# A change to a kernel

A Trainium2 kernel in raw Bass. Each change is traced through the code before it is run; then its result is given, and at the end why.

## The inputs

From the reference program:

~~~python
D_MODEL = 2048
BATCH = 1
SEQ = 512
DEPTH = 1
HEAD_DIM = 128
HEADS_PER_GROUP = 4
DILATED_GROUPS = ((128, 1), (512, 4), (2048, 16))
N_ATTN_HEADS = HEADS_PER_GROUP * len(DILATED_GROUPS)
ATTN_WIDTH = N_ATTN_HEADS * HEAD_DIM
ATTN_OUT_WIDTH = HEADS_PER_GROUP * HEAD_DIM
ATTN_BLOCK = 128
ROPE_THETA = 10000.0
CONV_CHANNELS = D_MODEL // 2
CONV_WIDTH = 31
N_BRANCHES = 2
IN_SPLITS = [ATTN_WIDTH, 2 * ATTN_WIDTH, 3 * ATTN_WIDTH, 3 * ATTN_WIDTH + 2 * CONV_CHANNELS]
IN_COLS = 3 * ATTN_WIDTH + 2 * CONV_CHANNELS + N_BRANCHES * D_MODEL
PEER_HEADS = 8
PEER_N_KEYS = 128
PEER_N_EXPERTS = PEER_N_KEYS * PEER_N_KEYS
PEER_QUERY_DIM = 256
PEER_HALF = PEER_QUERY_DIM // 2
PEER_TOPK = 16
PEER_CHUNK = 128
NORM_EPS = 1e-6
MASK_VALUE = -1e30
kernel_name = 'hybrid_dilated_conformer_peer_block'
_drawn_inputs = setup_inputs
def setup_inputs(seed: int = 0) -> dict:
    key = jax.random.key(seed)
    ks = jax.random.split(key, 20)
    f32 = jnp.float32
    D = D_MODEL
    nrm = lambda k, shape, scale: jax.random.normal(k, shape, f32) * scale
    return {
        'x': nrm(ks[0], (BATCH, SEQ, D), 1.0),
        'c': nrm(ks[1], (BATCH, D), 1.0),
        'positions': (jnp.arange(SEQ, dtype=jnp.int32)[None, :]
                      + jax.random.randint(ks[2], (BATCH, 1), 0, 4096, dtype=jnp.int32)),
        'ada_w': nrm(ks[3], (DEPTH, D, 6 * D), 0.5 * D ** -0.5),
        'ada_b': nrm(ks[4], (DEPTH, 6 * D), 0.01),
        'norm_gains': 1.0 + nrm(ks[5], (DEPTH, 4, D), 0.05),
        'w_in': nrm(ks[6], (DEPTH, D, IN_COLS), D ** -0.5),
        'w_attn_o': nrm(ks[7], (DEPTH, ATTN_OUT_WIDTH, D), ATTN_OUT_WIDTH ** -0.5),
        'conv_w': nrm(ks[8], (DEPTH, CONV_WIDTH, 1, CONV_CHANNELS), CONV_WIDTH ** -0.5),
        'conv_b': nrm(ks[9], (DEPTH, CONV_CHANNELS), 0.01),
        'conv_ln_g': 1.0 + nrm(ks[10], (DEPTH, CONV_CHANNELS), 0.05),
        'conv_ln_b': nrm(ks[11], (DEPTH, CONV_CHANNELS), 0.01),
        'w_conv_o': nrm(ks[12], (DEPTH, CONV_CHANNELS, D), CONV_CHANNELS ** -0.5),
        'w_out': nrm(ks[13], (DEPTH, D, D), D ** -0.5),
        'peer_w_q': nrm(ks[14], (DEPTH, D, PEER_HEADS * PEER_QUERY_DIM), D ** -0.5),
        'peer_sub_keys': nrm(ks[15], (DEPTH, PEER_HEADS, 2, PEER_N_KEYS, PEER_HALF), PEER_HALF ** -0.5),
        'peer_down': nrm(ks[16], (DEPTH, PEER_N_EXPERTS, D), D ** -0.5),
        'peer_up': nrm(ks[17], (DEPTH, PEER_N_EXPERTS, D), (PEER_HEADS * PEER_TOPK) ** -0.5),
    }
def setup_inputs(seed=0):
    import zlib
    import numpy as np
    out = dict(_drawn_inputs(seed))
    spreads = {}
    factors = {'conv_ln_b': 3.607}
    for name, (base, spread) in spreads.items():
        noise = np.random.default_rng([zlib.crc32(name.encode()), seed]).standard_normal(out[name].shape)
        drawn = base * np.exp(spread * noise) if base else spread * noise
        out[name] = __import__('jax').numpy.asarray(drawn.astype(out[name].dtype))
    for name, factor in factors.items():
        out[name] = (out[name] * factor).astype(out[name].dtype)
    return out
~~~

## The kernel

This version passes the check below. Parts that the changes do not touch are left out, as marked.

~~~python
import concourse.bass as bass
from concourse import mybir
from contextlib import ExitStack
import itertools
D = 2048
S = 512
P = 128
DH = 128
HG = 4
NG = 3
DILATIONS = (1, 4, 16)
AW = NG * HG * DH
CC = D // 2
# ... lines 14 to 17 left out
KT = D // P
TT = S // P
NT = 512
# ... lines 21 to 45 left out
S_ADAB = S_C + KT
S_GAIN = S_ADAB + 6 * KT
S_CB = S_GAIN + 4 * KT
# ... lines 49 to 112 left out
def low_counts():
    on_dve = {(2, 2), (2, 3), (3, 0), (3, 1)}
    for g in range(NG):
        on_dve |= {(5 + 3 * g, 2), (5 + 3 * g, 3), (6 + 3 * g, 0), (6 + 3 * g, 1), (6 + 3 * g, 2)}
    count, n = {}, [0, 0]
    for chunk in itertools.product(range(13), range(4)):
        n[chunk in on_dve] += 1
# ... lines 120 to 125 stand in the diff
    def did(self, ins):
        ins.then_inc(self.sem, 1)
        self.n += 1
        return self.n
    def seen(self, value):
        self.eng.wait_ge(self.sem, value)
    def link(self, ins):
        self.seen(self.did(ins))
def block_kernel(nc, x, ada_w, w_in, w_attn_o, w_conv_o, w_out, w_q, down, up, keysT, pos, small, const, out):
# ... lines 135 to 142 left out
    with ctx:
        def sem(name):
            return ctx.enter_context(nc.semaphore(name))
# ... lines 146 to 148 left out
        back = ctx.enter_context(nc.sbuf_tensor("back", [P, 24528], fp32))
        psum = ctx.enter_context(nc.psum_tensor("psum", [P, 8 * 512], fp32))
        ps = psum[:, :].rearrange("p (b n) -> p b n", b=8)
        KB = 256
        def view(kb, *dims):
            size = 1
            for d in dims:
                size *= d
            where, start = (front, int(kb * KB)) if kb < FRONT else (back, int(kb * KB) - FRONT * KB)
            a = where[:, start:start + size]
            if len(dims) == 2:
                return a.rearrange("p (a b) -> p a b", a=dims[0])
            if len(dims) == 3:
                return a.rearrange("p (a b c) -> p a b c", a=dims[0], b=dims[1])
            return a
        def parts(name, kb, a, b):
            t = nc.alloc_sbuf_tensor_at(name, [P, a * b], fp32r, offset=front_start + kb * 1024)
            return t[:, :].rearrange("p (a b) -> p a b", a=a)
        w_low = parts("w_low", 0, 16, NT)
        x_high = parts("x_high", 32, KT, S)
        x_low = parts("x_low", 64, KT, S)
        w_high = parts("w_high", 96, 8, NT)
        wl = [w_low[:, 4 * s:4 * s + 4, :] for s in range(4)]
        wh = [w_high[:, 4 * s:4 * s + 4, :] for s in range(2)]
        ring = [view(8 * s, 4, NT) for s in range(4)]
        first_ada = [view(kb, 4, NT) for kb in (169, 177, 185, 152)]
        first_sum = [view(144 + 2 * j, NT) for j in range(2)]
        junk0 = view(32, D)
        xt = view(112, TT, D)
        sig = view(112, HG, S)
        sm = [view(112 + 4 * b, TT, 2 * P) for b in range(2)]
        probT = [view(120 + 4 * b, TT * 2, P) for b in range(2)]
# ... lines 181 to 186 stand in the diff
        cosT = view(161, S)
        sinT = view(163, S)
        rt1 = view(165, S)
        rt2 = view(167, S)
        ln_std = view(165, S)
# ... lines 192 to 199 left out
        csil = view(201.5, KT)
        colA = view(201.6, KT)
        colB = view(201.7, KT)
        modc = view(201.8, 4, KT)
# ... lines 204 to 222 left out
        gain = sml[:, S_GAIN:S_GAIN + 4 * KT].rearrange("p (g k) -> p g k", g=4)
        adab = sml[:, S_ADAB:S_ADAB + 6 * KT].rearrange("p (g k) -> p g k", g=6)
        tring = [view(8 * s, 4, NT) for s in range(3)]
        x_row = [view(8 * s, D) for s in range(3)]
        hT = view(32, KT, S)
        mixT = view(112, KT, S)
        ada_ring = [view(64 + 8 * s, D) for s in range(4)]
        acc = [view(169 + 8 * s, D) for s in range(2)]
        sgc = view(185, HG, S)
        sqt = view(185, HG, S - P)
        keys = [view(104, KT, P), view(169, KT, P)]
        sc = [view(kb, KT, P) for kb in (169, 144, 152, 160)]
        row = view(191, S - P)
        h2r = view(177, D)
        diag = view(24, 32, 32)
        g3r = view(28, NT)
        zs = view(30, NT)
        d_row = [view(kb, D) for kb in D_KB]
        u_row = [view(kb, D) for kb in U_KB]
# ... lines 242 to 261 left out
        scr_o = nc.dram_tensor("attn_parts", [NG, S, OW], fp32, kind="Internal").ap()
        consts_in = sem("consts_in")
        pos_in = sem("pos_in")
        x_in = [sem(f"x_in{t}") for t in range(TT)]
        ada_in = [sem(f"ada_in{s}") for s in range(4)]
# ... lines 267 to 272 stand in the diff
        h_high = sem("h_high")
        csil_ready = sem("csil_ready")
        xn_ready = sem("xn_ready")
        std_ready = sem("std_ready")
        xT_done = sem("xT_done")
# ... lines 278 to 284 left out
        glu_ready = sem("glu_ready")
        rope_ready = sem("rope_ready")
# ... lines 287 to 290 left out
        p_ready = sem("p_ready")
        z_ready = sem("z_ready")
        pT_done = sem("pT_done")
        pT_ready = sem("pT_ready")
        pv_done = sem("pv_done")
# ... lines 296 to 320 left out
        adaT_done = sem("adaT_done")
        modc_ready = sem("modc_ready")
# ... lines 323 to 354 left out
        def _(sp):
            def ada_load(q):
                for i in range(4):
                    for j in range(2):
                        n = 8 * q + 2 * i + j
                        if n >= 4:
                            sp.wait_ge(ada_used, n - 3)
                        c0 = (1 - j) * D + q * NT
                        nc.sync.dma_start(first_ada[n % 4], ada_w[i * NT:(i + 1) * NT, c0:c0 + NT]
                                          .rearrange("(k p) c -> p k c", p=P)).then_inc(ada_in[n % 4], 16)
# ... lines 365 to 370 stand in the diff
                        sp.wait_ge(w_used, 3 * (G - 1) + s + 1)
# ... lines 372 to 377 stand in the diff
            w_load(GLU0, 1)
            w_load(GLU0 + CC + NT, 2)
            w_load(GLU0 + NT, 3)
            for g in range(NG):
                for part in range(3):
                    w_load(g * NT + part * AW, 4 + 3 * g + part)
            at = 0
            def put(dst, src):
                nonlocal at
                if at >= 3:
                    whole, value = ENDS[at - 3]
                    sp.wait_ge(g_done if whole else t_used, value)
                nc.sync.dma_start(dst[at % 3], src).then_inc(t_in[at % 3], 16)
                at += 1
            def rows(w, r0, n, c0):
                put([r[:, 0:n // P, :] for r in tring], w[r0:r0 + n, c0:c0 + NT].rearrange("(k p) c -> p k c", p=P))
            def stores(J):
                sp.wait_ge(out_ready, J + 1)
                r0 = 32 * J
                for c in range(4):
                    nc.sync.dma_start(out[r0:r0 + 32, c * NT:(c + 1) * NT], zs[32 * c:32 * c + 32, :]).then_inc(out_stored, 16)
# ... lines 399 to 406 left out
            sp.wait_ge(proj_done, 52)
            nc.sync.dma_start(keys[0].rearrange("p k c -> p (k c)"), keysT).then_inc(keys_in, 16)
            for c, (t0, n) in enumerate(TAIL):
                for cg in range(4):
                    for s in range(4):
                        rows(w_in, s * NT, NT, GATE0 + cg * NT)
                        behind(c)
                    for s in range(4):
                        rows(w_in, s * NT, NT, GATE0 + D + cg * NT)
                        behind(c)
                    for s in range(2):
                        rows(w_attn_o, s * 2 * P, 2 * P, cg * NT)
                        behind(c)
                    for s in range(2):
                        rows(w_conv_o, s * NT, NT, cg * NT)
                        behind(c)
                if c == 1:
                    sp.wait_ge(routed, 4)
                    nc.sync.dma_start(keys[1].rearrange("p k c -> p (k c)"), keysT).then_inc(keys_in, 16)
                for i in range(4):
                    for s in range(4):
                        rows(w_out, s * NT, NT, i * NT)
# ... lines 429 to 432 left out
                for i in range(4):
                    for s in range(4):
                        rows(w_q, s * NT, NT, i * NT)
# ... lines 436 to 438 left out
            sp.wait_ge(out_stored, 64 * GROUPS)
        @block.gpsimd
        def _(pool):
            def low(G, s):
                pool.wait_ge(w_high_done, 4 * G + s + 1)
# ... lines 444 to 447 left out
                    pool.wait_ge(h_high, k + 1)
                    nc.gpsimd.tensor_tensor(x_low[:, k, :], h_tmp[k % 2], x_high[:, k, :].bitcast(fp32),
                                            ALU.subtract).then_inc(hT_ready, 1)
            for G in range(1, 13):
                for s in range(4):
# ... lines 453 to 462 stand in the diff
                nc.gpsimd.indirect_dma_start(
# ... lines 464 to 470 stand in the diff
                    if i % 128 < 32 and i % 8 == 0:
                        pool.wait_ge(routed, 4 * (i // 128) + i % 128 // 8 + 1)
                    if prev is not None:
                        pool.wait_ge(dots_done, prev + 1)
                    if i == WIDE:
# ... lines 476 to 478 left out
                if b >= 0:
                    s, _, prev = U_SLOT[b]
                    if prev is not None:
# ... lines 482 to 486 left out
        def _(pe):
# ... lines 488 to 496 left out
            def columns(bank, at, sums, count):
                for k in range(count):
                    ins = mm(ps[:, bank, at + k:at + k + 1], sums[:, k * P:(k + 1) * P], ones[:, 0:1], True, True)
                return ins
# ... lines 501 to 504 left out
            def split_ready(G, s):
                pe.wait_ge(w_low_dve if (G, s) in LOW_ON_DVE else w_low_done, LOW_COUNT[G, s])
            def project_chunk(G, half, s):
                split_ready(G, s)
                for m in range(4):
                    cols = slice(m * P, (m + 1) * P)
                    for k in range(4):
                        ins = product(ps[:, 4 * half + m, :], wh[s % 2][:, k, cols], wl[s][:, k, cols],
                                      x_high[:, 4 * s + k, :], x_low[:, 4 * s + k, :],
                                      s == 0 and k == 0, s == 3 and k == 3)
                    if s == 3:
# ... lines 516 to 524 stand in the diff
                    for t in range(TT):
                        for k in range(4):
                            ins = product(ps[:, 4 * half + t, :], tokens(x_high, 4 * s + k, t), tokens(x_low, 4 * s + k, t),
                                          wh[s % 2][:, k, :], wl[s][:, k, :],
                                          s == 0 and k == 0, s == 3 and k == 3)
# ... lines 530 to 534 left out
            for q in range(4):
# ... lines 536 to 540 left out
                columns(3, 0, first_sum[0], 4)
                columns(3, 4, first_sum[1], 4).then_inc(modT_done, 1)
# ... lines 543 to 548 left out
            pe.wait_ge(glu_ready, 4)
            project(3, 0)
            for g, dil in enumerate(DILATIONS):
                if g == 0:
                    pe.wait_ge(sig_ready, 8)
                project(4 + 3 * g, 1)
                if g == 0:
# ... lines 556 to 561 stand in the diff
                    return x_[:, k, :].rearrange("p (l r) -> p r l", r=TT)[:, t, :]
                project_tokens(6 + 3 * g, 1, tokens)
                pe.wait_ge(rope_ready, 8 * g + 8)
                def scores(h):
                    H = HG * g + h
# ... lines 567 to 576 left out
                def turn(h):
# ... lines 578 to 584 left out
                    for b in range(TT):
                        for half in ((0, 1) if g == 0 and b else (1,)):
                            ins = nc.tensor.transpose(T_[:, 2 * b + half, :], sm[h % 2][:, b, half * P:(half + 1) * P], ident)
                    ins.then_inc(pT_done, 1)
                def values(h):
# ... lines 590 to 599 left out
                    ins.then_inc(pv_done, 1)
# ... lines 601 to 619 left out
            def attention_turned(t):
                pe.wait_ge(og_used, HG * NG * (t + 1))
                if t >= 2:
                    pe.wait_ge(attnT_ready, t - 1)
                for h in range(HG):
# ... lines 625 to 638 stand in the diff
                                 modc[:, 3, 4 * c + kb:4 * c + kb + 1].to_broadcast([P, 32]), ident, True, True)
                ins.then_inc(g3_done, 1)
            def h2_quarter(J, i):
                if i or J:
                    pe.wait_ge(h2r_ready, 4 * J + i)
# ... lines 644 to 652 left out
            def weighted_rows(b):
# ... lines 654 to 659 left out
                for c in range(4):
                    ins = mm(ps[32 * c:32 * c + 32, 4 + J % 2, :], diag[:, b % 32, :],
                             u_row[s][:, c * NT:(c + 1) * NT], b % 32 == 0, b % 32 == 31)
# ... lines 663 to 667 left out
            def x2_rows(J):
                pe.wait_ge(zstd_ready, J + 1)
                for kb in range(4):
                    for c in range(4):
                        ins = mm(ps[32 * c:32 * c + 32, 7, kb * P:(kb + 1) * P],
                                 mixT[:, 4 * c + kb, 32 * J:32 * J + 32], ident, True, True)
# ... lines 674 to 699 left out
            def tail(c):
                t0, n = TAIL[c]
                tok = slice(t0, t0 + n)
                def group(chunks, per, src, place, free, base, between=None):
                    for s in range(chunks):
                        r = tring[chunk_in()]
                        for m in range(4):
                            if s == 0 and free is not None:
# ... lines 708 to 715 left out
                        if s == 0 and between is not None:
# ... lines 717 to 724 left out
                for cg in range(4):
# ... lines 726 to 738 left out
                        pe.wait_ge(attnT_ready, 1 if c == 0 else TT)
                    group(2, 2, attnT, plain, act_took, ATOOK[c, "gc", cg])
                    if cg == 0:
                        pe.wait_ge(convT_ready, CO)
                    group(2, 4, cv, plain, dve_took, VTOOK[c, "ao", cg])
# ... lines 744 to 751 stand in the diff
                            pe.wait_ge(act_took, ATOOK[c, "out", i])
                            squares(sqt, 4, i == 1, False).then_inc(sqs_used, 1)
                    if i == 0:
                        pe.wait_ge(mix_ready, 16 * (c + 1))
                        group(4, 4, mixT, mix_at, dve_took, VTOOK[c, "co", 3], before)
                    else:
                        group(4, 4, mixT, mix_at, act_took, ATOOK[c, "out", i - 1], before)
                    if c == 0 and i == 0:
                        modulation_columns(3)
# ... lines 761 to 775 left out
                pe.wait_ge(h2_ready, KT * (c + 1))
# ... lines 777 to 792 left out
        def _(act):
# ... lines 794 to 801 left out
            A(csil, sml[:, S_C:S_C + KT], ACT.Silu).then_inc(csil_ready, 1)
            for t in range(TT):
                act.wait_ge(x_in[t], 16)
                st.link(A(junk0, xt[:, t, :], ACT.Square, accum_out=ssq[:, t:t + 1]))
            A(std[:, 0:TT], ssq[:, 0:TT], ACT.Sqrt, scale=1.0 / D, bias=eps).then_inc(std_ready, 1)
# ... lines 807 to 809 left out
            def first_high(G, s):
                act.wait_ge(w_in_sem[s], 16 * (G + 1))
                if G or s > 1:
                    if s == 1:
                        act.wait_ge(proj_done, 4 * G)
                    else:
                        act.wait_ge(w_used, 3 * G + (0, 0, 1, 2)[s])
                A(wh[s % 2], ring[s], ACT.Copy).then_inc(w_high_done, 1)
            for q in range(4):
                first_high(0, q)
                act.wait_ge(ab_ready, q + 1)
                for k in range(4 * q, 4 * q + 4):
# ... lines 822 to 824 left out
                    st.link(A(h_tmp[k % 2], ps[:, k % 3, :], ACT.Identity, scale=colA[:, k:k + 1], bias=colB[:, k:k + 1]))
                    A(x_high[:, k, :], h_tmp[k % 2], ACT.Copy).then_inc(h_high, 1)
            for i in range(2):
                first_high(2 * i + 1, 0)
                for m in range(4):
                    act.wait_ge(proj_done, 8 * i + m + 1)
                    if i:
                        act.wait_ge(glu_ready, m + 1)
# ... lines 833 to 841 left out
            for g in range(NG):
# ... lines 843 to 846 left out
                for t in range(TT):
                    act.wait_ge(proj_done, 16 + 12 * g + 8 + t + 1)
                    if g:
                        act.wait_ge(pv_done, HG * g)
# ... lines 851 to 858 left out
                for h in range(HG):
                    H = HG * g + h
                    act.wait_ge(pT_done, H + 1)
                    if H >= 2:
                        act.wait_ge(pv_done, H - 1)
# ... lines 864 to 871 left out
                    act.wait_ge(pv_done, H + 1)
# ... lines 873 to 876 left out
                act.wait_ge(z_ready, HG * (g + 1))
# ... lines 878 to 880 left out
                if more:
                    first_high(7 + 3 * g, 2)
                    first_high(7 + 3 * g, 3)
                    for G in (8 + 3 * g, 9 + 3 * g):
                        for s in range(4):
                            first_high(G, s)
# ... lines 887 to 910 left out
            def h2_quarters(J):
                for i in range(4):
# ... lines 913 to 915 left out
                    A(h2r[:, i * NT:(i + 1) * NT], ps[:, 7, :], ACT.Copy).then_inc(h2r_ready, 1)
# ... lines 917 to 931 left out
            def z_std(J):
                act.wait_ge(zss_done, J + 1)
                A(zq[:, 1:2], ps[:, 7, 0:1], ACT.Sqrt, scale=1.0 / D, bias=eps).then_inc(zstd_ready, 1)
# ... lines 935 to 962 left out
            def tail(c):
                t0, n = TAIL[c]
                tok = slice(t0, t0 + n)
# ... lines 966 to 998 left out
                A(row[:, 0:n], ps[:, 6, 0:n], ACT.Sqrt, scale=1.0 / D, bias=eps).then_inc(std2_ready, 1)
# ... lines 1000 to 1006 left out
                A(row[:, 0:n], ps[:, 6, 0:n], ACT.Sqrt, scale=1.0 / D, bias=eps).then_inc(std2_ready, 1)
                for k in range(KT):
                    act.wait_ge(h2n_ready, 4 * c + k // 4 + 1)
                    A(hT[:, k, tok], hT[:, k, tok], ACT.Identity, scale=modc[:, 2, k:k + 1], bias=modc[:, 1, k:k + 1]).then_inc(h2_ready, 1)
# ... lines 1011 to 1033 left out
        def _(dve):
# ... lines 1035 to 1038 left out
            st.link(V.tensor_copy(rt1, cosT.bitcast(i32)))
            st.link(V.tensor_scalar(rt1, rt1, inv_freq, None, ALU.mult))
            st.link(V.tensor_scalar(rt2, rt1, 1.0 / TWO_PI, ROUND, ALU.mult, ALU.add))
            st.link(V.tensor_scalar(rt2, rt2, ROUND, None, ALU.subtract))
            for c in (PI_C1, PI_C2, PI_C3):
                st.link(V.scalar_tensor_tensor(rt1, rt2, -c, rt1, ALU.mult, ALU.add))
            st.link(V.tensor_scalar(rt2, rt1, TWO_PI / 4, None, ALU.add))
            st.link(V.tensor_scalar(cosT, rt2, TWO_PI / 2, -TWO_PI, ALU.is_gt, ALU.mult))
            st.link(V.tensor_tensor(rt2, rt2, cosT, ALU.add))
            st.link(V.tensor_scalar(rt1, rt1, PI, -PI, ALU.min, ALU.max))
            V.tensor_scalar(rt2, rt2, PI, -PI, ALU.min, ALU.max).then_inc(angle_ready, 1)
            dve.wait_ge(csil_ready, 1)
            def normalise():
                dve.wait_ge(std_ready, 1)
                st.link(V.reciprocal(rstd[:, 0:TT], std[:, 0:TT]))
                for t in range(TT):
                    V.tensor_scalar(xt[:, t, :], xt[:, t, :], rstd[:, t:t + 1], None, ALU.mult).then_inc(xn_ready, 1)
            for q in range(4):
                for i in range(4):
                    for kk in range(4):
                        for j in range(2):
                            n = 8 * q + 2 * i + j
                            total, part = first_sum[j], first_ada[n % 4][:, kk, :]
                            weight = csil[:, 4 * i + kk:4 * i + kk + 1]
                            if kk == 0:
                                dve.wait_ge(ada_in[n % 4], 16 * (n // 4 + 1))
                            if i == 0 and kk == 0:
                                ins = V.tensor_scalar(total, part, weight, None, ALU.mult)
                            else:
                                if kk == 0:
                                    dve.wait_ge(ada_used, n - 1)
                                else:
                                    st.seen(st.n - (0 if (kk, j) == (3, 1) else 1))
                                ins = V.scalar_tensor_tensor(total, part, weight, total, ALU.mult, ALU.add)
                            if kk < 3:
                                st.did(ins)
# ... lines 1075 to 1079 left out
                ks = slice(4 * q, 4 * q + 4)
                st.link(V.tensor_tensor(colA[:, ks], ps[:, 3, 0:4], adab[:, 1, ks], ALU.add))
                st.link(V.scalar_tensor_tensor(colA[:, ks], colA[:, ks], 1.0, gain[:, 0, ks], ALU.add, ALU.mult))
                V.tensor_tensor(colB[:, ks], ps[:, 3, 4:8], adab[:, 0, ks], ALU.add).then_inc(ab_ready, 1)
            dve.wait_ge(trig_ready, 2)
            st.link(V.tensor_scalar(sinT, sinT, sgn, None, ALU.mult))
            st.link(V.memset(u[:, :, 0:CW - 1], 0.0))
# ... lines 1087 to 1093 stand in the diff
                for j in range(1, CW):
                    for c in (c0, c0 + 1):
                        total, tap, src = conv_sum[c - c0], sc_w[:, c, j:j + 1], u[:, c, j:j + S]
                        if j == 1:
                            last[c] = st.did(V.tensor_scalar(total, src, tap, sml[:, S_CB + c:S_CB + c + 1], ALU.mult, ALU.add))
                        else:
                            st.seen(last[c])
# ... lines 1101 to 1111 stand in the diff
                    V.tensor_tensor(u[:, 4 * i + m, CW - 1:], ps[:, m, :], sig[:, m, :], ALU.mult).then_inc(glu_ready, 1)
                if i == 0:
                    dve.wait_ge(glu_ready, 2)
                    conv_pair(0, {7: (2, 2), 14: (2, 3), 20: (3, 0), 27: (3, 1)})
            def rope(dst, g, h, bank, n):
                dve.wait_ge(proj_done, n)
                dil = DILATIONS[g]
                src = ps[:, bank, :]
                st.did(V.tensor_tensor(rt1, src, cosT, ALU.mult))
                st.did(V.tensor_tensor(rt2[0:64, :], src[64:128, :], sinT[0:64, :], ALU.mult))
                st.link(V.tensor_tensor(rt2[64:128, :], src[0:64, :], sinT[64:128, :], ALU.mult))
                o = dst[:, h, :]
                if dil == 1:
                    ins = V.tensor_tensor(o, rt1, rt2, ALU.add)
                else:
                    ins = V.tensor_tensor(o.rearrange("p (r l) -> p l r", r=TT), rt1.rearrange("p (l r) -> p l r", r=TT),
                                          rt2.rearrange("p (l r) -> p l r", r=TT), ALU.add)
                ins.then_inc(rope_ready, 1)
                return ins
# ... lines 1131 to 1136 stand in the diff
                        if n:
                            dve.wait_ge(rope_ready, n)
# ... lines 1139 to 1145 stand in the diff
                    dve.wait_ge(s_done, H + 1)
                    if H >= 2:
                        dve.wait_ge(pT_done, H - 1)
                    m_ = mask0 if g == 0 else mask1[g].unsqueeze(1).to_broadcast([P, TT, P])
                    part = sm[h % 2][:, :, W0:]
                    V.scalar_tensor_tensor(part, S_[:, :, W0:], SCALE, m_, ALU.mult, ALU.add).then_inc(s_read, 1)
# ... lines 1152 to 1155 left out
                    st.link(V.tensor_reduce(mx, part, AX, ALU.max))
                    V.tensor_tensor(part, part, mx.unsqueeze(2).to_broadcast([P, TT, 2 * P - W0]), ALU.subtract).then_inc(centred, 1)
                    dve.wait_ge(p_ready, H + 1)
                    V.tensor_reduce(o_sb[:, :, HG * DH + HG + h], part, AX, ALU.add).then_inc(z_ready, 1)
            dve.wait_ge(proj_done, 52)
            tokens0 = slice(0, P)
            V.tensor_tensor(hT[:, :, tokens0], x_high[:, :, tokens0].bitcast(fp32), x_low[:, :, tokens0].bitcast(fp32),
                            ALU.add).then_inc(h_joined, 1)
            dve.wait_ge(lnsum_done, 1)
            for c in range(CO):
                V.scalar_tensor_tensor(cv[:, c, :], ps[:, 7, :], -1.0 / CC, cv[:, c, :], ALU.mult, ALU.add).then_inc(ln_centred, 1)
            for t in range(1, TT):
                tokens_t = slice(t * P, (t + 1) * P)
                V.tensor_tensor(hT[:, :, tokens_t], x_high[:, :, tokens_t].bitcast(fp32), x_low[:, :, tokens_t].bitcast(fp32),
                                ALU.add).then_inc(h_joined, 1)
# ... lines 1171 to 1173 left out
            st.link(V.tensor_tensor(stat_m, mx_[:, :, 0, :], mx_[:, :, 1, :], ALU.max))
            st.link(V.tensor_tensor(stat_m, stat_m, mx_[:, :, 2, :], ALU.max))
# ... lines 1176 to 1178 left out
            st.link(V.tensor_tensor(zz_, zz_, coef, ALU.mult))
            st.link(V.tensor_tensor(stat_d, zz_[:, :, 0, :], zz_[:, :, 1, :], ALU.add))
            st.link(V.tensor_tensor(stat_d, stat_d, zz_[:, :, 2, :], ALU.add))
            st.link(V.reciprocal(stat_d, stat_d))
            for g in range(NG):
                st.did(V.tensor_tensor(coef[:, :, g, :], coef[:, :, g, :], stat_d, ALU.mult))
            st.seen(st.n)
            dve.wait_ge(lnsq_done, 1)
            V.tensor_scalar(ln_std, ps[:, 7, :], 1.0 / CC, EPS, ALU.mult, ALU.add).then_inc(ln_var, 1)
            dve.wait_ge(ln_std_ready, 1)
            st.link(V.reciprocal(ln_r, ln_std))
            for c in range(CO):
                V.tensor_tensor(cv[:, c, :], cv[:, c, :], ln_r, ALU.mult).then_inc(ln_norm, 1)
            for t in range(TT):
                dve.wait_ge(og_in[t], 16)
                for g in range(NG):
                    for h in range(HG):
                        part = og[t][:, g, h * DH:(h + 1) * DH]
                        dst = og[t][:, 0, h * DH:(h + 1) * DH]
                        cf = coef[:, t, g, h:h + 1]
                        if g == 0:
                            ins = V.tensor_scalar(dst, part, cf, None, ALU.mult)
                        else:
                            dve.wait_ge(og_used, HG * (NG * t + g - 1) + h + 1)
# ... lines 1203 to 1212 stand in the diff
                    ins = V.scalar_tensor_tensor(modc[:, 2, :], modc[:, 2, :], 1.0, gain[:, 2, :], ALU.add, ALU.mult)
# ... lines 1214 to 1224 stand in the diff
                        ins = V.scalar_tensor_tensor(acc[j % 2], ada_ring[n % 4], csil[:, i:i + 1], acc[j % 2], ALU.mult, ALU.add)
                    ins.then_inc(ada2_used, 1)
            def top16(vals, inds, src, count):
                for i in range(count):
                    st.did(V.max(vals[:, i, 0:8], src[:, i, :]))
                st.seen(st.n)
                for i in range(count):
                    st.did(V.max_index(inds[:, i, 0:8], vals[:, i, 0:8], src[:, i, :]))
                st.seen(st.n)
                for i in range(count):
                    st.did(V.match_replace(src[:, i, :], vals[:, i, 0:8], src[:, i, :], LOWEST))
                st.seen(st.n)
                for i in range(count):
                    st.did(V.max(vals[:, i, 8:16], src[:, i, :]))
                st.seen(st.n)
                for i in range(count):
                    st.did(V.max_index(inds[:, i, 8:16], vals[:, i, 8:16], src[:, i, :]))
                st.seen(st.n)
# ... lines 1243 to 1245 left out
            def route(t, n):
# ... lines 1247 to 1250 left out
                st.did(V.tensor_copy(i12f, i12))
                for hh in range(2):
                    a_ = v12[:, 2 * hh, :].unsqueeze(2).to_broadcast([P, TK, TK])
                    b_ = v12[:, 2 * hh + 1, :].unsqueeze(1).to_broadcast([P, TK, TK])
                    st.did(V.tensor_tensor(cand[:, hh, :].rearrange("p (a b) -> p a b", a=TK), a_, b_, ALU.add))
                st.seen(st.n)
# ... lines 1257 to 1259 left out
                st.did(V.tensor_scalar(pair[:, :, 0, :], topi, 4, None, ALU.logical_shift_right))
                st.link(V.tensor_scalar(pair[:, :, 1, :], topi, TK - 1, None, ALU.bitwise_and))
                st.link(V.tensor_copy(pairf, pair.rearrange("p h b s -> p (h b s)")))
                st.link(V.tensor_tensor(hot, pairf.unsqueeze(2).to_broadcast([P, 4 * TK, TK]),
                                        iota.unsqueeze(1).to_broadcast([P, 4 * TK, TK]), ALU.is_equal))
                hot4 = hot.rearrange("p (m s) a -> p m s a", m=HG)
                st.link(V.tensor_tensor(hot4, hot4, i12f.unsqueeze(2).to_broadcast([P, HG, TK, TK]), ALU.mult))
                st.link(V.tensor_reduce(picked.rearrange("p h b s -> p (h b s)"), hot, AX, ALU.add))
                for j in range(4):
                    for s in range(4):
                        rows = picked[32 * j:32 * j + 32].rearrange("p h b (q s) -> p h b q s", s=4)
                        ins = V.scalar_tensor_tensor(in_blocks(idx4, t, j, s, n), rows[:, :, 0, :, s], float(P),
                                                     rows[:, :, 1, :, s], ALU.mult, ALU.add)
                ins.then_inc(routed, 1)
            def gates(t, n):
                dve.wait_ge(exp2_ready, 4 * t + n + 1)
                g_ = gate[:, 2 * n:2 * n + 2, :]
                st.link(V.tensor_reduce(den, g_, AX, ALU.add))
                st.link(V.reciprocal(rden, den))
                for j in range(4):
                    for s in range(4):
                        rows = g_[32 * j:32 * j + 32].rearrange("p h (q s) -> p h q s", s=4)
                        ins = V.tensor_tensor(in_blocks(gate4, t, j, s, n), rows[:, :, :, s],
                                              rden[32 * j:32 * j + 32].unsqueeze(2).to_broadcast([32, 2, 4]), ALU.mult)
                ins.then_inc(gate_ready, 1)
            def dot(b):
# ... lines 1286 to 1289 left out
                V.tensor_tensor_reduce(d_row[s], d_row[s], h2r, 1.0, 0.0, ALU.mult, ALU.add,
                                       pre[:, b // 16 % 2, b % 16:b % 16 + 1]).then_inc(dots_done, 1)
            def unit_act(n):
# ... lines 1293 to 1297 left out
                V.tensor_tensor(actv[:, n % 2, :], gel[:, n % 2, :], gate4[:, n // 8 % 2, at:at + 16], ALU.mult).then_inc(act_ready, 1)
            def finish(J):
# ... lines 1300 to 1304 left out
                st.link(V.reciprocal(zq[:, 2:3], zq[:, 1:2]))
                V.scalar_tensor_tensor(zs, ps[:, 4 + J % 2, :], zq[:, 2:3], g3r, ALU.mult, ALU.mult).then_inc(z_read, 1)
                dve.wait_ge(z_read, J + 1)
                dve.wait_ge(x2r_done, J + 1)
                V.tensor_tensor(zs, zs, ps[:, 7, :], ALU.add).then_inc(out_ready, 1)
# ... lines 1310 to 1332 left out
                if c == 1:
                    retrieve(PACE[chunk_at - 1 - tail_chunks(0)])
            def tail(c):
                t0, n = TAIL[c]
                tok = slice(t0, t0 + n)
# ... lines 1338 to 1344 stand in the diff
                        dve.wait_ge(g_done, DONE[c, "ao", cg] + m + 1)
                        mixed = mixT[:, mix_at(4 * cg + m), tok]
# ... lines 1347 to 1353 stand in the diff
                        V.tensor_tensor(sgc[:, m, 0:n], sgc[:, m, 0:n], ps[:, m, 0:n], ALU.mult).then_inc(dve_took, 1)
                    for m in range(4):
                        dve.wait_ge(dve_took, VTOOK[c, "co", cg] + m + 1)
                        mixed = mixT[:, mix_at(4 * cg + m), tok]
# ... lines 1358 to 1366 stand in the diff
                dve.wait_ge(std2_ready, 2 * c + 1)
                st.link(V.reciprocal(row[:, 0:n], row[:, 0:n]))
                for i in range(4):
                    y_ = hT[:, 4 * i:4 * i + 4, tok]
                    st.did(V.tensor_tensor(y_, y_, row[:, 0:n].unsqueeze(1).to_broadcast(wide), ALU.mult))
                st.seen(st.n)
                for t in range(n // P):
                    tokens_t = slice(t0 + t * P, t0 + (t + 1) * P)
                    for m in range(4):
                        dve.wait_ge(g_done, DONE[c, "x", t] + m + 1)
                        for k in range(4):
                            ins = V.scalar_tensor_tensor(mixT[:, 4 * m + k, tokens_t], hT[:, 4 * m + k, tokens_t],
                                                         modc[:, 0, 4 * m + k:4 * m + k + 1], ps[:, m, k * P:(k + 1) * P],
                                                         ALU.mult, ALU.add)
# ... lines 1381 to 1384 left out
                st.link(V.reciprocal(row[:, 0:n], row[:, 0:n]))
                for i in range(4):
                    V.tensor_tensor(hT[:, 4 * i:4 * i + 4, tok], mixT[:, 4 * i:4 * i + 4, tok],
                                    row[:, 0:n].unsqueeze(1).to_broadcast(wide), ALU.mult).then_inc(h2n_ready, 1)
# ... lines 1389 to 1398 left out
_OUT = ((1, S, D), "float32")
# ... lines 1400 to 1420 left out
def kernel(x, c, positions, ada_w, ada_b, norm_gains, w_in, w_attn_o, conv_w, conv_b, conv_ln_g, conv_ln_b,
# ... lines 1422 to 1425 left out
    def columns(a, n):
        return np.asarray(a).reshape(n, P).T
    small = np.concatenate([
        columns(c, KT), columns(ada_b, 6 * KT), columns(norm_gains, 4 * KT), columns(conv_b, CO),
        columns(conv_ln_g, CO), columns(conv_ln_b, CO),
        np.asarray(conv_w).reshape(CW, CO, P).transpose(2, 1, 0).reshape(P, CO * CW)], axis=1)
    keysT = np.asarray(peer_sub_keys).reshape(2 * PH, P, P).transpose(2, 0, 1).reshape(P, 2 * PH * P)
    ins = {
        "x": np.asarray(x)[0], "ada_w": np.asarray(ada_w)[0], "w_in": np.asarray(w_in)[0],
# ... lines 1435 to 1443 left out
    out = nc.dram_tensor("out_0", (S, D), mybir.dt.float32, kind="ExternalOutput").ap()
    block_kernel(nc, *args, out)
    r = run_bass_kernel_spmd(nc, [arrays], core_ids=[0])
    return r.results[0]["out_0"].reshape(1, S, D)
~~~

## The check

Each version is built for the chip and then run in the instruction-level simulator with its race detector on. The run must end, and the outputs must be finite and agree with the reference within bounds. A version can fail by a data race, a semaphore race, a deadlock, NaN or inf, wrong values, a read of memory that it has not written, or a refusal by the build. The simulator fills memory that was never written with NaN and refuses most reads of bytes that still belong to an earlier tile. The race detector takes semaphore waits and drains, with what follows from them, as order. Queue order serves between TensorE's matmuls and transposes, except in the row-tile case below; on another engine it does not order a compute instruction's write after an earlier compute instruction's read, whatever the distance. It also counts as data races, when nothing orders them, two engines on one PSUM bank and 32-partition quadrant, reads included; two matmuls from different row tiles of one tiling mode into one bank and quadrant; and two Pool instructions in which different Q7 cores both read or both write the same 16 partitions, the cores being counted from each operand's start partition. A wait on an engine's compute instruction covers its earlier compute instructions. Most reads of SBUF or PSUM bytes last written under another tensor's name are refused, padding included.

## Change 1, to the kernel above

~~~diff
--- before.py
+++ after.py
@@ -120,6 +120,7 @@
         count[chunk] = n[chunk in on_dve]
     return on_dve, count
 LOW_ON_DVE, LOW_COUNT = low_counts()
+EARLY = (3, 4, 7, 10)
 class Steps:
     def __init__(self, eng, sem):
         self.eng, self.sem, self.n = eng, sem, 0
@@ -181,6 +182,8 @@
         OW = HG * DH + 2 * HG
         o_sb = view(128, TT, OW)
         og = [view(112 + 6 * t, NG, HG * DH) for t in range(TT)]
+        early_ada = [[view(kb, 4, NT) for kb in ((120, 128, 177, 185) if i == 0 else (112, 120, 177, 185))] for i in range(len(EARLY))]
+        early_sum = [view(136.25 + 2 * e, NT) for e in range(2)]
         UW = S + CW - 1
         u = view(144, CO, UW)
         cv = u[:, :, 0:S]
@@ -267,6 +270,10 @@
         ada_used = sem("ada_used")
         ada2_in = [sem(f"ada2_in{s}") for s in range(4)]
         ada2_used = sem("ada2_used")
+        early_in = [sem(f"early_in{s}") for s in range(4)]
+        early_used = sem("early_used")
+        early_done = sem("early_done")
+        early_read = sem("early_read")
         w_in_sem = [sem(f"w_in{s}") for s in range(4)]
         w_used = sem("w_used")
         w_high_done, w_low_done, w_low_dve = sem("w_high_done"), sem("w_low_done"), sem("w_low_dve")
@@ -365,6 +372,15 @@
             def chunk(s, c0):
                 nc.sync.dma_start(ring[s], w_in[s * NT:(s + 1) * NT, c0:c0 + NT]
                                   .rearrange("(k p) c -> p k c", p=P)).then_inc(w_in_sem[s], 16)
+            def early_load(G, half):
+                phase = EARLY.index(G)
+                j, q = phase // 2, 2 * (phase % 2) + half
+                for i in range(4):
+                    n = 8 * phase + 4 * half + i
+                    if n >= 4:
+                        sp.wait_ge(early_used, n - 3)
+                    nc.sync.dma_start(early_ada[phase][i], ada_w[i * NT:(i + 1) * NT, (2 + j) * D + q * NT:(2 + j) * D + (q + 1) * NT]
+                                      .rearrange("(k p) c -> p k c", p=P)).then_inc(early_in[i], 16)
             def w_load(c0, G):
                 for s in range(4):
                     if s < 3:
@@ -372,6 +388,14 @@
                     else:
                         sp.wait_ge(proj_done, 4 * G)
                     chunk(s, c0)
+                    if G - 1 in EARLY and s in (0, 2):
+                        if s == 0 and G - 1 == EARLY[1]:
+                            sp.wait_ge(glu_ready, 8)
+                        if s == 0 and G - 1 > EARLY[1]:
+                            heads = HG * ((G - 5) // 3)
+                            sp.wait_ge(pv_done, heads)
+                            sp.wait_ge(z_ready, heads)
+                        early_load(G - 1, s // 2)
             for q in range(4):
                 ada_load(q)
                 chunk(q, GLU0 + CC)
@@ -453,10 +477,10 @@
                     if (G, s) not in LOW_ON_DVE:
                         low(G, s)
             pool.wait_ge(h_joined, 4)
-            for n in range(4 * KT):
+            for n in range(2 * KT):
                 if n >= 4:
                     pool.wait_ge(ada2_used, n - 3)
-                j, i = n // KT, n % KT
+                j, i = 2 + n // KT, n % KT
                 nc.gpsimd.dma_start(ada_ring[n % 4], ada_w[i * P:(i + 1) * P, (2 + j) * D:(3 + j) * D]).then_inc(ada2_in[n % 4], 16)
             def gather(table, row_, b, into):
                 t, c = b // 128, b % 128
@@ -464,7 +488,7 @@
                     out=row_, out_offset=None, in_=table[:, :],
                     in_offset=bass.IndirectOffsetOnAxis(ap=idx4[:, t % 2, c:c + 1], axis=0),
                 ).then_inc(into, 16)
-            pool.wait_ge(ada2_used, 4 * KT)
+            pool.wait_ge(ada2_used, 2 * KT)
             for i in range(BLOCKS + UP_LAG):
                 if i < BLOCKS:
                     s, _, prev = D_SLOT[i]
@@ -516,9 +540,22 @@
                         ins.then_inc(proj_done, 1)
                 if s < 3:
                     ins.then_inc(w_used, 1)
+            def early_columns(G, half):
+                phase = EARLY.index(G)
+                if G == EARLY[0]:
+                    pe.wait_ge(glu_ready, 8)
+                else:
+                    pe.wait_ge(rope_ready, 8 * ((G - 4) // 3) + 4)
+                pe.wait_ge(early_used, 8 * phase + 8)
+                columns(4 * half, 0, early_sum[0], 4)
+                columns(4 * half, 4, early_sum[1], 4).then_inc(early_done, 1)
             def project(G, half):
                 for s in range(4):
+                    if s == 0 and G - 2 in EARLY:
+                        pe.wait_ge(early_read, EARLY.index(G - 2) + 1)
                     project_chunk(G, half, s)
+                    if s == 2 and G - 1 in EARLY:
+                        early_columns(G - 1, 1 - half)
             def project_tokens(G, half, tokens):
                 for s in range(4):
                     split_ready(G, s)
@@ -556,6 +593,7 @@
                     pe.wait_ge(glu_ready, 8)
                 project(5 + 3 * g, 0)
                 pe.wait_ge(rope_ready, 8 * g + 4)
+                pe.wait_ge(early_read, EARLY.index(4 + 3 * g) + 1)
                 def tokens(x_, k, t):
                     if dil == 1:
                         return x_[:, k, t * P:(t + 1) * P]
@@ -625,14 +663,14 @@
                     ins = nc.tensor.transpose(ps[:, 4 + t % 2, h * P:(h + 1) * P], og[t][:, 0, h * P:(h + 1) * P], ident)
                 ins.then_inc(attnT_done, 1)
             def modulation_columns(j):
-                if j == 0:
+                if j == 2:
                     pe.wait_ge(ln_var, 1)
                 else:
-                    pe.wait_ge(modc_ready, j)
-                pe.wait_ge(ada2_used, KT * (j + 1))
+                    pe.wait_ge(modc_ready, 2)
+                pe.wait_ge(ada2_used, KT * (j - 1))
                 columns(7, KT * j, acc[j % 2], KT).then_inc(adaT_done, 1)
             def g3_rows():
-                pe.wait_ge(modc_ready, 4)
+                pe.wait_ge(modc_ready, 3)
                 for kb in range(4):
                     for c in range(4):
                         ins = mm(ps[32 * c:32 * c + 32, 7, kb * P:(kb + 1) * P],
@@ -744,8 +782,8 @@
                     if c == 0 and cg == 0:
                         for t in range(1, TT):
                             attention_turned(t)
-                    if c == 0 and cg:
-                        modulation_columns(cg - 1)
+                    if c == 0 and cg == 2:
+                        modulation_columns(2)
                 for i in range(4):
                     def before():
                         if i:
@@ -1087,7 +1125,7 @@
             def low(G, s):
                 dve.wait_ge(w_high_done, 4 * G + s + 1)
                 V.tensor_tensor(wl[s], ring[s], wh[s % 2].bitcast(fp32), ALU.subtract).then_inc(w_low_dve, 1)
-            def conv_pair(c0, lows):
+            def conv_pair(c0, lows, early=None):
                 if c0:
                     dve.wait_ge(conv_ready, c0)
                 last = {}
@@ -1101,11 +1139,43 @@
                             last[c] = st.did(V.scalar_tensor_tensor(total, src, tap, total, ALU.mult, ALU.add))
                     if j in lows:
                         low(*lows[j])
+                    if early is not None and j == 18:
+                        early_modulation(early, 4)
                 for c in (c0, c0 + 1):
                     st.seen(last[c])
                     V.scalar_tensor_tensor(cv[:, c, :], cv[:, c, :], sc_w[:, c, 0:1], conv_sum[c - c0],
                                            ALU.mult, ALU.add).then_inc(conv_ready, 1)
+            def early_condition(G):
+                phase = EARLY.index(G)
+                for half in range(2):
+                    if phase:
+                        dve.wait_ge(early_done, phase)
+                    for i in range(4):
+                        n = 8 * phase + 4 * half + i
+                        dve.wait_ge(early_in[i], 16 * (n // 4 + 1))
+                        for k in range(4):
+                            part, weight = early_ada[phase][i][:, k, :], csil[:, 4 * i + k:4 * i + k + 1]
+                            total = early_sum[half]
+                            if i == 0 and k == 0:
+                                ins = V.tensor_scalar(total, part, weight, None, ALU.mult)
+                            else:
+                                if k:
+                                    st.seen(st.n)
+                                else:
+                                    dve.wait_ge(early_used, n)
+                                ins = V.scalar_tensor_tensor(total, part, weight, total, ALU.mult, ALU.add)
+                            if k < 3:
+                                st.did(ins)
+                            else:
+                                ins.then_inc(early_used, 1)
+            def early_modulation(G, bank):
+                phase = EARLY.index(G)
+                j, ks = phase // 2, slice(8 * (phase % 2), 8 * (phase % 2) + 8)
+                dve.wait_ge(early_done, phase + 1)
+                V.tensor_tensor(modc[:, j, ks], ps[:, bank, 0:8], adab[:, 2 + j, ks], ALU.add).then_inc(early_read, 1)
             for i in range(2):
+                if i == 1:
+                    early_condition(EARLY[0])
                 for m in range(4):
                     dve.wait_ge(sig_ready, 4 * i + m + 1)
                     dve.wait_ge(proj_done, 8 * i + 4 + m + 1)
@@ -1131,6 +1201,9 @@
             dve.wait_ge(glu_ready, 8)
             for g in range(NG):
                 W0 = 0 if g == 0 else P
+                early_condition(4 + 3 * g)
+                if g == 0:
+                    early_modulation(EARLY[0], 0)
                 for part, dst in ((0, q_sb), (1, k_sb)):
                     for h in range(HG):
                         n = 8 * g + 4 * part + h
@@ -1139,7 +1212,7 @@
                         rope(dst, g, h, 4 * (1 - part) + h, 16 + 12 * g + 4 * part + h + 1)
                     if part == 0:
                         conv_pair(2 * g + 2, {2: (5 + 3 * g, 2), 9: (5 + 3 * g, 3), 15: (6 + 3 * g, 0), 22: (6 + 3 * g, 1),
-                                                29: (6 + 3 * g, 2)})
+                                                29: (6 + 3 * g, 2)}, 4 + 3 * g)
                 for h in range(HG):
                     H = HG * g + h
                     S_ = psum[:, 1024 * (h % 2):1024 * (h % 2) + 1024].rearrange("p (b k) -> p b k", b=TT)
@@ -1203,10 +1276,16 @@
                             ins = V.scalar_tensor_tensor(dst, part, cf, dst, ALU.mult, ALU.add)
                         ins.then_inc(og_used, 1)
             def modulation(j):
-                dve.wait_ge(adaT_done, j + 1)
-                ins = V.tensor_tensor(modc[:, j, :], ps[:, 7, KT * j:KT * (j + 1)], adab[:, 2 + j, :], ALU.add)
+                if j < 2:
+                    dve.wait_ge(early_read, len(EARLY))
+                else:
+                    dve.wait_ge(adaT_done, j - 1)
+                    ins = V.tensor_tensor(modc[:, j, :], ps[:, 7, KT * j:KT * (j + 1)], adab[:, 2 + j, :], ALU.add)
+                if j == 1:
+                    return
+                if j == 3:
+                    st.link(ins)
                 if j in (0, 3):
-                    st.link(ins)
                     ins = V.tensor_tensor(modc[:, j, :], modc[:, j, :], gain[:, 1 if j == 0 else 3, :], ALU.mult)
                 elif j == 2:
                     st.link(ins)
@@ -1214,11 +1293,9 @@
                 ins.then_inc(modc_ready, 1)
             def condition(j, first, last):
                 for i in range(first, last):
-                    n = KT * j + i
+                    n = KT * (j - 2) + i
                     dve.wait_ge(ada2_in[n % 4], 16 * (n // 4 + 1))
                     if i == 0:
-                        if j >= 2:
-                            dve.wait_ge(adaT_done, j - 1)
                         ins = V.tensor_scalar(acc[j % 2], ada_ring[n % 4], csil[:, 0:1], None, ALU.mult)
                     else:
                         dve.wait_ge(ada2_used, n)
@@ -1338,7 +1415,7 @@
                 wide = [P, 4, n]
                 for cg in range(4):
                     if c == 0:
-                        condition(cg, 0, 10)
+                        condition(2 + cg // 2, 8 * (cg % 2), 8 * (cg % 2) + 5)
                     passed(c, 9)
                     for m in range(4):
                         dve.wait_ge(act_took, ATOOK[c, "ga", cg] + m + 1)
@@ -1347,7 +1424,7 @@
                         V.tensor_tensor(mixed, mixed, ps[:, m, 0:n], ALU.mult).then_inc(dve_took, 1)
                     passed(c, 2)
                     if c == 0:
-                        condition(cg, 10, 12)
+                        condition(2 + cg // 2, 8 * (cg % 2) + 5, 8 * (cg % 2) + 6)
                     for m in range(4):
                         dve.wait_ge(act_took, ATOOK[c, "gc", cg] + m + 1)
                         dve.wait_ge(g_done, DONE[c, "co", cg] + m + 1)
@@ -1358,9 +1435,12 @@
                         V.tensor_tensor(mixed, mixed, sgc[:, m, 0:n], ALU.add).then_inc(mix_ready, 1)
                     passed(c, 1)
                     if c == 0:
-                        condition(cg, 12, KT)
-                        if cg:
-                            modulation(cg - 1)
+                        condition(2 + cg // 2, 8 * (cg % 2) + 6, 8 * (cg % 2) + 8)
+                        if cg == 0:
+                            modulation(0)
+                            modulation(1)
+                        if cg == 2:
+                            modulation(2)
                 if c == 0:
                     modulation(3)
                 passed(c, 16)
~~~

### Trace

1. Hunks in order.
- `EARLY = (3, 4, 7, 10)`: four phases.
- `early_ada` at KB 120/128/177/185 (phase 0) and 112/120/177/185 (later phases), 8 KB each. `early_sum` at 136.25 and 138.25, 2 KB each.
- Seven new semaphores: `early_in[0..3]`, `early_used`, `early_done`, `early_read`.
- SP: `early_load`, called from `w_load` for G = 4, 5, 8, 11 at s = 0 and 2.
- Pool: 32 loads instead of 64, `j = 2 + n // KT`; final wait `2 * KT`.
- PE: `early_columns` in `project` after s = 2, bank 0 or 4; new `early_read` waits.
- PE `modulation_columns`: only j = 2 and 3, bank 7; `g3_rows` waits 3.
- DVE: `early_condition`, `early_modulation` (also inside `conv_pair` at j = 18), rewritten `modulation`, `condition` and tail split.

2. Are values placed correctly? Phase 0..3 gives `j, q` = (0, 0/1), (0, 2/3), (1, 0/1), (1, 2/3). The DMA takes `ada_w` rows i*512.. and columns (2+j)*2048 + q*512. DVE weights part k by `csil[:, 4*i+k]`, which is row block 4i+k. `columns` turns 512 sums into four columns, so halves land at 0:4 and 4:8, and `ks` is 0:8 or 8:16 with `adab[:, 2+j, ks]`. The mapping is complete for j = 0 and 1.

3. Load counts. n runs 0..31. For n = 4, `early_used` >= 1 means n = 0 was consumed. DVE waits `early_in[i]` >= 16*(n//4+1): n = 0 gives 16, n = 17 gives 80, n = 31 gives 128. Each slot has one DMA in flight, because n is issued only after n-4 is consumed. No wait can be met by another load's partial increments.

4. Phase change of buffers: n = 8 goes to KB 112 (`sig`). SP waits `glu_ready` 8, the last read of `sig`. n = 9 goes to KB 120, last read by n = 4, while `early_used` >= 6 is held. n = 10 and 11 reuse 177/185 after n = 6 and 7. Closed.

5. Phase 0 load at G = 4, s = 0 follows `w_used` >= 10, so PE has run chunk (3,0). KB 120..136 was `xt`, whose transposes precede `project(3, 0)` on PE; 177/185 were `first_ada`, consumed before `ab_ready`. `h_tmp` and `conv_sum` sit in omitted lines, so their overlap cannot be judged; the verdict does not use them.

6. Phases 2 and 3: 112 is `sm`, 120 is `probT`. For G = 8, heads = 4*((8-5)//3) = 4; for G = 11, 8. `pv_done` 4 covers PE's reads of `sm` and `probT` and the attention operands; `z_ready` 4 covers DVE's last read of `sm`. `o_sb` is 2080 floats, 8.125 KB, ending at 136.125, below `early_sum` at 136.25. `early_sum` ends at 140.25, before `u` at 144. `q_sb`, `k_sb` and `v_sb` have omitted addresses; whichever lies at 177 or 185 was last read by PE before `pv_done`.

7. Do later writers of those bytes wait for DVE's reads? The rope output follows `st.link`, whose wait covers earlier DVE instructions. The ACT copy of values follows `proj_done` of G = 6+3g, and PE reached that after `rope_ready` 8g+4. `sm` and `probT` writes come later still. Closed.

8. DVE chain in `early_condition`. k = 0, i = 0 writes the sum; k = 1..3 wait `st.seen(st.n)`. The k = 3 instruction increments `early_used` instead, and the next i waits `early_used >= n`, exactly the n completed groups. Every read-after-write here has a semaphore; by the Trainium skill's VectorE page the DRAIN after each op does not make one safe. Reuse of the sums in phase p waits `early_done >= p`.

9. Bank 0, phase 0. `project(4, 1)` writes banks 4..7, and after s = 2 `early_columns(3, 0)` writes bank 0, after `glu_ready` 8 (DVE's last read of banks 0..3). DVE reads bank 0 after `early_done` 1; PE's `project(5, 0)` waits `early_read` 1 before writing it. By the skill's PSUM page, first_mm clears bits over its whole bank; bank 0 holds no open group and bits are cleared, not data, so the eight single columns survive.

10. Bank 4, phases 1..3. `early_columns(4, 1)` waits `rope_ready` 4; for 7, 12; for 10, 20: the query ropes that read banks 4..7 are done. PE meanwhile accumulates in banks 0..3. `project_tokens` waits `early_read` 2, 3, 4 before touching banks 4..7. No collision.

11. Deadlock, phase 0. SP at (4,2) needs `w_used` 12, then `early_used` 1..4. DVE reaches `early_condition(3)` after `conv_pair(0)`, needing (3,1) high, whose chunk was loaded in `w_load(.., 3)`. PE (3,2) needs no i = 1 product. PE at (4,2) increments `w_used` to 15 before `early_columns`; SP can then load phase 1 half 1.

12. Deadlock, g = 0. DVE `early_condition(4)` needs `early_done` 1, from PE at (4,2), which needs `early_used` 8 and `glu_ready` 8, both earlier on DVE. `early_modulation(3, 0)` then frees (5,0). In `conv_pair`, low (5,2) at j = 2 lets PE pass s = 2; low (6,0) at j = 15 needs `w_used` 18, incremented before the columns; at j = 18 `early_done` 2 follows. No cycle.

13. Deadlock, g = 1. SP after chunk (8,0) waits `pv_done` 4 and `z_ready` 4. `w_used` 22 already means PE is in G = 7. ACT's `first_high(8, s)` comes after its `z_ready` wait, so attention does not need chunk (8,1). DVE then waits phase 2, whose half 1 needs `w_used` 24 and `early_used` 17..20. g = 2 repeats it with 8 heads. Closed.

14. `modulation`. j = 0 waits `early_read` 4, multiplies by gain 1, increments to 1; j = 1 returns; j = 2 waits `adaT_done` 1, gives 2; j = 3 waits 2, gives 3. PE waits 2 for columns(3) and 3 for `g3_rows`. Is `modc[:, 0]` settled before the DVE read in the tail? `st.link` in modulation(2) comes later and covers it. ACT's reads of rows 1 and 2 follow `h2n_ready` from DVE.

15. Tail split: cg 0 and 1 do j = 2, i = 0..4, 5, 6..7, then 8..12, 13, 14..15; cg 2 and 3 do j = 3. n reaches 31, matching 32 Pool loads. PE columns(2) at cg 2 wait `ada2_used` 16; columns(3) wait 32, met after DVE's cg 3, which precedes `mix_ready` 16. The removed `adaT_done` wait protected reuse of `acc`; now `acc[0]` and `acc[1]` each serve once. Bank 7 is rewritten only after `modc_ready` 2, i.e. after DVE's read.

16. Operands: DVE reads one PSUM input with SBUF `adab`; full 128 partitions throughout, so start quadrants agree. DMA rows are 512 contiguous floats on 128 partitions.

17. Weighing: no printed line yields a fault. The riskiest access is the DMA into `sm`/`probT` at G = 8 and 11, closed by `sp.wait_ge(pv_done, heads)` and `sp.wait_ge(z_ready, heads)`. What remains is an overlap with addresses in omitted lines, chiefly `conv_sum`. The forecast is a pass.

Verdict before the run: it passes the check (chance of passing: 80 in 100).

### Result

The version passed the check.

## Why change 1 passed

A near version failed with a data race:

~~~text
RaceCondition: Single-core race (core 0)
WRITE(back) without proper synchronization with prior op READ(back) which is DVE instruction #414, but this WRITE is only synchronized with DVE instructions through #413. The current op is SDMA packets on HWDGE queue of SP (qSPDynamicHW) engines 0,1,2,3,4,5,6,7,8,9,10,11,12,13,14,15 (#81 on engine 0).
Prior Instruction I-18787 : DVE TensorReduce wait:S[p_ready]>=4 out=[dt.float32@back_set+4615:[[24528, 128], [520, 4]]] in=[dt.float32@back_set+1024:[[24528, 128], [256, 4], [1, 256]]] op=AluOpType.add axis=AxisListType.X  update:S[z_ready]++1
[cut]
~~~

From that version to this one:

~~~diff
--- before.py
+++ after.py
@@ -392,4 +392,8 @@
                         if s == 0 and G - 1 == EARLY[1]:
                             sp.wait_ge(glu_ready, 8)
+                        if s == 0 and G - 1 > EARLY[1]:
+                            heads = HG * ((G - 5) // 3)
+                            sp.wait_ge(pv_done, heads)
+                            sp.wait_ge(z_ready, heads)
                         early_load(G - 1, s // 2)
             for q in range(4):
~~~

The riskiest place is `early_load` for phase 2. `early_ada[2][0]` is `view(112, ...)`, 8 KB, exactly over `sm[0]` and `sm[1]`.

The near run shows it. The reduce waits `p_ready` >= 4 and writes `back_set+4615`. That is `o_sb` plus 512+4+3, head 3, which puts `back_set` at KB 112. Its input `back_set+1024` is therefore KB 116, `sm[1]`. The writer is a DMA on SP's queue, likely n = 16, for which `early_used` 13 was its only new wait.

At `w_load` G = 8, s = 0, `w_used` 22 shows that PE finished chunk (7,0). In PE's program this follows group 0's `values`, so `pv_done` 4 is already implied. DVE's final reduce depends on `p_ready`, not on PE, and that PE progress does not cover it. In the printed code ACT waits `z_ready` only before `first_high(7 + 3 * g, 2)`, so chunks (7,2) and (7,3) follow the reduce, but `w_used` 22 counts no further than (7,0). The message agrees: synchronized through #413, the read is #414.

`sp.wait_ge(z_ready, heads)` with heads = 4 is incremented by that very reduce and closes the pair; for G = 11 heads = 8. The added `pv_done` wait is not what this pair needs. That `z_ready` alone suffices is not run.

On a chip. No chip run of this version is shown, and a pass in the simulator leaves that open.

The trace in hindsight. The forecast was right. Step 6 decided it, and step 17 named the access and lines the near version lacked.

One step is false in part. Step 15: "met after DVE's cg 3, which precedes mix_ready 16". The last `condition` slice of cg 3 (i = 14..15) stands after the `mix_ready` increments. There is still no cycle, because that slice needs only the Pool loads and `ada2_used`, before `modulation(3)`.

Steps 5 and 6 left addresses open: `h_tmp`, `conv_sum`, and q, k and v. "whichever lies at 177 or 185 was last read by PE before `pv_done`" was a guess over left-out lines. The pass settles for the simulator that no reported race arises there. Step 13's order on ACT also passes over left-out lines.

To carry over. When DMA prefetches are moved into a buffer that still serves another phase, list each engine's last reader of those bytes and find a wait that covers that reader, on its own semaphore, on a later compute instruction of its engine, or on an instruction of another engine that had itself waited for it; a matmul-progress count covers PE's reads but not a DVE reduce that PE never waits for.
